# A change to a kernel

A Trainium2 kernel in Tile for eight cores. Each change is traced through the code before it is run; then its result is given, and at the end why.

## The inputs

From the reference program:

~~~python
D_MODEL = 1024
BATCH = 1
SEQ = 1024
DEPTH = 2
MIX_WIDTH = D_MODEL
LRU_WIDTH = MIX_WIDTH // 2
LRU_HEADS = 8
LRU_HEAD_DIM = LRU_WIDTH // LRU_HEADS
LRU_CONV_WIDTH = 4
LRU_C = 8.0
SB_HEADS = 8
SB_HEAD_DIM = (MIX_WIDTH - LRU_WIDTH) // SB_HEADS
SB_WIDTH = SB_HEADS * SB_HEAD_DIM
Q_BLOCK = 128
IN_PROJ_WIDTH = 2 * LRU_WIDTH + 3 * SB_WIDTH
CONF_WIDTH = D_MODEL
CONF_CONV_WIDTH = 31
D_FF = 4 * D_MODEL
RMS_EPS = 1e-6
LN_EPS = 1e-5
N_EVEN = (DEPTH + 1) // 2
N_ODD = DEPTH // 2
kernel_name = "hybrid_rglru_stickbreak_conformer_trunk"
~~~

The reference program's inputs, by name, type and shape, before any split over the cores:

~~~text
x: bfloat16 [1, 1024, 1024]
ev_norm_g: bfloat16 [1, 1024]
ev_w_in: bfloat16 [1, 1024, 2560]
ev_conv_w: bfloat16 [1, 4, 512]
ev_conv_b: bfloat16 [1, 512]
ev_gate_a_w: bfloat16 [1, 8, 64, 64]
ev_gate_a_b: bfloat16 [1, 512]
ev_gate_x_w: bfloat16 [1, 8, 64, 64]
ev_gate_x_b: bfloat16 [1, 512]
ev_lam: bfloat16 [1, 512]
ev_w_out: bfloat16 [1, 1024, 1024]
od_norm_g: bfloat16 [1, 1024]
od_pw1_w: bfloat16 [1, 1024, 2048]
od_pw1_b: bfloat16 [1, 2048]
od_dw_w: bfloat16 [1, 31, 1024]
od_dw_b: bfloat16 [1, 1024]
od_ln_g: bfloat16 [1, 1024]
od_ln_b: bfloat16 [1, 1024]
od_pw2_w: bfloat16 [1, 1024, 1024]
od_pw2_b: bfloat16 [1, 1024]
mlp_norm_g: bfloat16 [2, 1024]
mlp_w1: bfloat16 [2, 1024, 4096]
mlp_w2: bfloat16 [2, 4096, 1024]
final_g: bfloat16 [1024]
~~~

## The kernel

This version passes the check below.

~~~python
from concourse import mybir
import concourse.bass as bass
from concourse.kernels.custom_comms.mesh import tile_mesh_allgather_device, tile_mesh_alltoall_device
A8 = ("core_a", "core_b", "hbm")
RG = [list(range(8))]
AL = mybir.AluOpType
AF = mybir.ActivationFunctionType
AX = mybir.AxisListType
BF = mybir.dt.bfloat16
F32 = mybir.dt.float32
I32 = mybir.dt.int32
NEG = -30000.0
def input_shard_spec():
    return {
        "ev_conv_w": (None, None, A8), "ev_conv_b": (None, A8),
        "ev_gate_a_w": (None, A8, None, None), "ev_gate_x_w": (None, A8, None, None),
        "ev_gate_a_b": (None, A8), "ev_gate_x_b": (None, A8), "ev_lam": (None, A8),
        "od_dw_w": (None, None, A8), "od_dw_b": (None, A8),
        "mlp_w1": (None, None, A8), "mlp_w2": (None, A8, None),
    }
def kernel(tc, ins, outs):
    nc = tc.nc
    out = outs[0]
    V, S, T, G, D = nc.vector, nc.scalar, nc.tensor, nc.gpsimd, nc.sync
    pid = nc.partition_id()
    x = ins["x"][0]
    with tc.sbuf_pool(name="const", bufs=1) as cp, \
            tc.sbuf_pool(name="work", bufs=2) as wp, \
            tc.psum_pool(name="psum", bufs=1) as pp:
        def big(name):
            return pp.tile([128, 512], F32, name=name, tag="big", bufs=5)
        def small(shape, dt, name):
            return pp.tile(shape, dt, name=name, tag="small", bufs=2)
        def ct(shape, dt, name):
            return cp.tile(shape, dt, name=name)
        idb = ct([128, 128], BF, "idb")
        G.memset(idb[:], 0.0)
        G.affine_select(out=idb[:], in_=idb[:], compare_op=AL.not_equal, fill=1.0, base=0, pattern=[[-1, 128]], channel_multiplier=1)
        idf = ct([128, 128], F32, "idf")
        G.memset(idf[:], 0.0)
        G.affine_select(out=idf[:], in_=idf[:], compare_op=AL.not_equal, fill=1.0, base=0, pattern=[[-1, 128]], channel_multiplier=1)
        mhalf = ct([128, 4], F32, "mhalf")
        V.memset(mhalf[:], -0.5)
        ones = ct([128, 128], BF, "ones")
        V.memset(ones[:], 1.0)
        onesf = ct([128, 128], F32, "onesf")
        V.memset(onesf[:], 1.0)
        ones1k = ct([128, 128], BF, "ones1k")
        V.memset(ones1k[:], 1.0 / 1024)
        low = ct([128, 128], BF, "low")
        G.affine_select(out=low[:], in_=ones[:], compare_op=AL.is_gt, fill=0.0, base=0, pattern=[[-1, 128]], channel_multiplier=1)
        mneg = ct([128, 128], BF, "mneg")
        zero = ct([128, 128], BF, "zero")
        V.memset(zero[:], 0.0)
        G.affine_select(out=mneg[:], in_=zero[:], compare_op=AL.is_gt, fill=NEG, base=0, pattern=[[1, 128]], channel_multiplier=-1)
        xt = [wp.tile([128, 4, 1024], BF, name=f"xt{h}", tag="exB", bufs=2) for h in range(2)]
        def load_x(h):
            for j in range(4):
                r0 = 512 * h + 128 * j
                D.dma_start(out=xt[h][:, j, :], in_=x[r0:r0 + 128, :])
        rowg = ct([8, 128], BF, "rowg")
        rows = ct([8, 128], BF, "rows")
        V.memset(rows[:], 0.0)
        rowb = ct([96, 128], BF, "rowb")
        wi = cp.tile([128, 8, 5, 64], BF, name="wi", tag="wi")
        w_in = ins["ev_w_in"][0].rearrange("(k p) f -> p k f", p=128)
        D.dma_start(out=rowg[:], in_=ins["ev_norm_g"][0].rearrange("(k p) -> k p", p=128))
        load_x(0)
        for pos, seg in enumerate((1, 0, 2, 3, 4)):
            (S if pos < 2 else G).dma_start(out=wi[:, :, pos, :], in_=w_in[:, :, bass.ds(pid * 64 + 512 * seg, 64)])
        D.dma_start(out=rows[0:4, 0:64], in_=ins["ev_conv_w"][0])
        D.dma_start(out=rows[4:5, 0:64], in_=ins["ev_conv_b"][:, :])
        D.dma_start(out=rows[5:6, 0:64], in_=ins["ev_gate_a_b"][:, :])
        D.dma_start(out=rows[5:6, 64:128], in_=ins["ev_gate_x_b"][:, :])
        D.dma_start(out=rows[6:7, 0:64], in_=ins["ev_lam"][:, :])
        gw = ct([64, 128], BF, "gw")
        D.dma_start(out=gw[:, 0:64], in_=ins["ev_gate_a_w"][0, 0])
        D.dma_start(out=gw[:, 64:128], in_=ins["ev_gate_x_w"][0, 0])
        load_x(1)
        D.dma_start(out=rowb[0:1, :], in_=ins["od_pw1_b"][:, bass.ds(pid * 128, 128)])
        D.dma_start(out=rowb[1:2, :], in_=ins["od_pw1_b"][:, bass.ds(pid * 128 + 1024, 128)])
        D.dma_start(out=rowb[2:3, :], in_=ins["od_dw_b"][:, :])
        D.dma_start(out=rowb[3:34, :], in_=ins["od_dw_w"][0])
        gr = {"ev": 8}
        r0 = 34
        for nm, ap in (("m0", ins["mlp_norm_g"][0]), ("od", ins["od_norm_g"][0]),
                       ("m1", ins["mlp_norm_g"][1]), ("lg", ins["od_ln_g"][0]), ("lb", ins["od_ln_b"][0]),
                       ("pb", ins["od_pw2_b"][0]), ("fg", ins["final_g"])):
            D.dma_start(out=rowb[r0:r0 + 8, :], in_=ap.rearrange("(k p) -> k p", p=128))
            gr[nm] = 32 + r0
            r0 += 8
        wo = cp.tile([128, 8, 1024], BF, name="wo", tag="wo")
        for q in range(4):
            for hf in range(2):
                D.dma_start(out=wo[64 * hf:64 * hf + 64, 2 * q:2 * q + 2], in_=ins["ev_w_out"][0][512 * hf + 128 * q:512 * hf + 128 * q + 128, :].rearrange("(r p) f -> p r f", p=64))
        pw1 = ct([128, 8, 2, 128], BF, "pw1")
        pw2 = ct([128, 8, 1024], BF, "pw2")
        w1 = [ct([128, 8, 512], BF, "w1_0")]
        w2 = [ct([128, 4, 1024], BF, "w2_0")]
        def load_mlp(l):
            s1 = ins["mlp_w1"][l].rearrange("(k p) f -> p k f", p=128)
            s2 = ins["mlp_w2"][l].rearrange("(k p) f -> p k f", p=128)
            for q in range(4):
                D.dma_start(out=w1[l][:, 2 * q:2 * q + 2], in_=s1[:, 2 * q:2 * q + 2])
            for q in range(4):
                D.dma_start(out=w2[l][:, q:q + 1], in_=s2[:, q:q + 1])
        load_mlp(0)
        pw = ins["od_pw1_w"][0].rearrange("(k p) f -> p k f", p=128)
        for s in range(2):
            D.dma_start(out=pw1[:, :, s, :], in_=pw[:, :, bass.ds(pid * 128 + 1024 * s, 128)])
        p2 = ins["od_pw2_w"][0].rearrange("(k p) f -> p k f", p=128)
        for q in range(8):
            D.dma_start(out=pw2[:, q:q + 1], in_=p2[:, q:q + 1])
        vec = ct([128, 128], F32, "vec")
        warm = ct([1, 1], F32, "warm")
        S.activation(out=warm[:], in_=onesf[0:1, 0:1], func=AF.Square)
        gps = small([128, 8], BF, "gps")
        T.transpose(gps[:], rowg[:], idb[0:8, 0:8])
        V.tensor_copy(vec[:, 8:16], gps[:])
        def vec_early():
            vps = small([128, 8], BF, "vps")
            T.transpose(vps[:], rows[:], idb[0:8, 0:8])
            V.tensor_copy(vec[:, 0:8], vps[:])
        def rsqrt(v, shape, name):
            y = wp.tile(shape, F32, name=name + "y")
            t = wp.tile(shape, F32, name=name + "t")
            V.tensor_scalar(out=t[:].bitcast(I32), in0=v.bitcast(I32), scalar1=1, scalar2=None, op0=AL.logical_shift_right)
            V.tensor_scalar(out=y[:].bitcast(I32), in0=t[:].bitcast(I32), scalar1=-1.0, scalar2=1597463007.0, op0=AL.mult, op1=AL.add)
            for _ in range(2):
                V.tensor_tensor(out=t[:], in0=y[:], in1=y[:], op=AL.mult)
                V.scalar_tensor_tensor(out=t[:], in0=t[:], scalar=-0.5, in1=v, op0=AL.mult, op1=AL.mult)
                V.scalar_tensor_tensor(out=y[:], in0=t[:], scalar=1.5, in1=y[:], op0=AL.add, op1=AL.mult)
            return y
        wtap = ct([128, 32], BF, "wtap")
        V.memset(wtap[:, 31:32], 0.0)
        def vec_late():
            vps2 = small([128, 96], BF, "vps2")
            T.transpose(vps2[:, 0:90], rowb[0:90, :], idb[0:90, 0:90])
            V.tensor_copy(vec[:, 32:122], vps2[:, 0:90])
            V.tensor_scalar(out=bg2[:], in0=vc(33), scalar1=0.5, scalar2=None, op0=AL.mult)
        def vc(i, n=1):
            return vec[:, i:i + n]
        wprep = cp.tile([128, 4608], BF, name="wprep", tag="wprep")
        whi = wprep[:, 0:2560].rearrange("p (k s f) -> p k s f", k=8, s=5)
        wlo = wprep[:, 2560:4608].rearrange("p (k s f) -> p k s f", k=8, s=4)
        def w_hi(p0, p1, act, ks=range(8)):
            for k in ks:
                if act:
                    S.activation(out=whi[:, k, p0:p1], in_=wi[:, k, p0:p1], func=AF.Copy, scale=vc(8 + k))
                else:
                    V.tensor_scalar(out=whi[:, k, p0:p1], in0=wi[:, k, p0:p1], scalar1=vc(8 + k), scalar2=None, op0=AL.mult)
        def w_lo(p0, p1, eng):
            for k in range(8):
                eng.scalar_tensor_tensor(out=wlo[:, k, p0:p1], in0=wi[:, k, p0:p1], scalar=vc(8 + k), in1=whi[:, k, p0:p1], op0=AL.mult, op1=AL.subtract)
        c8 = ct([128, 4], F32, "c8")
        bg2 = ct([128, 1], F32, "bg2")
        def prep_c8():
            S.activation(out=c8[:, 0:1], in_=vc(6), func=AF.Softplus, scale=-1.0)
            V.tensor_scalar(out=c8[:, 1:2], in0=c8[:, 0:1], scalar1=4.0, scalar2=None, op0=AL.mult)
            V.tensor_scalar(out=c8[:, 2:3], in0=c8[:, 0:1], scalar1=-4.0, scalar2=None, op0=AL.mult)
            V.tensor_scalar(out=c8[:, 3:4], in0=vc(5), scalar1=0.5, scalar2=None, op0=AL.mult)
        xr = [ct([128, 8, 64], F32, f"xr{h}") for h in range(2)]
        xT = [wp.tile([128, 8, 512], BF, name=f"xT{h}", tag="exA", bufs=2) for h in range(2)]
        qT = [ct([64, 512], BF, f"qT{h}") for h in range(2)]
        kT = [ct([64, 512], BF, f"kT{h}") for h in range(2)]
        vt = [ct([128, 4, 64], BF, f"vt{h}") for h in range(2)]
        xe = [ct([128, 515], F32, f"xe{h}") for h in range(2)]
        V.memset(xe[0][:, 0:3], 0.0)
        hs = [ct([64, 512], F32, f"hs{h}") for h in range(2)]
        Y = [ct([128, 8, 64], BF, f"Y{h}") for h in range(2)]
        sss = {}
        def tr_x(h, j):
            tp = small([128, 8, 128], BF, "tp")
            for k in range(8):
                T.transpose(tp[:, k, :], xt[h][:, j, k * 128:(k + 1) * 128], idb[:])
            V.tensor_copy(xT[h][:, :, j * 128:(j + 1) * 128], tp[:])
        def stats(h, js=range(4)):
            ss = sss[h] = wp.tile([128, 4], F32, name="ss")
            for j in js:
                junk = wp.tile([128, 1024], BF, name="junk", tag="t2k", bufs=8)
                S.activation(out=junk[:], in_=xt[h][:, j, :], func=AF.Square, accum_out=ss[:, j:j + 1])
        def stats_pe(h, js):
            ss = sss[h]
            gm = small([128, 4, 128], F32, "gm")
            for j in js:
                c = slice(j * 128, (j + 1) * 128)
                for k in range(8):
                    T.matmul(gm[:, j, :], lhsT=xT[h][:, k, c], rhs=xT[h][:, k, c], start=(k == 0), stop=(k == 7))
            for j in js:
                junk = wp.tile([128, 128], F32, name="dgr", bufs=4)
                V.scalar_tensor_tensor(out=junk[:], in0=gm[:, j, :], scalar=1.0, in1=idf[:], op0=AL.mult, op1=AL.mult, accum_out=ss[:, j:j + 1])
        rss, rbs = {}, {}
        def rstd(h):
            ss = sss[h]
            G.tensor_scalar(out=ss[:], in0=ss[:], scalar1=1.0 / 1024, scalar2=1e-6, op0=AL.mult, op1=AL.add)
            rs = rss[h] = wp.tile([128, 4], F32, name="rs")
            G.tensor_tensor(out=rs[:], in0=ss[:], in1=mhalf[:], op=AL.pow)
            dgs4 = []
            for j in range(4):
                dg = wp.tile([128, 128], F32, name="dgr", bufs=4)
                V.tensor_scalar(out=dg[:], in0=idf[:], scalar1=rs[:, j:j + 1], scalar2=None, op0=AL.mult)
                dgs4.append(dg)
            yield
            rp = small([128, 512], F32, "rp")
            for j in range(4):
                T.matmul(rp[:, j * 128:(j + 1) * 128], lhsT=onesf[:], rhs=dgs4[j][:], start=True, stop=True)
            rbs[h] = wp.tile([128, 512], F32, name="rb", tag="rb", bufs=2)
            S.copy(rbs[h][:], rp[:])
        def two(h, name, s0):
            p = big(name)
            for i, w in enumerate((whi, wlo)):
                for k in range(8):
                    T.matmul(p[:], lhsT=w[:, k, s0:s0 + 2, :].rearrange("p a b -> p (a b)"), rhs=xT[h][:, k, :],
                             start=(i == 0 and k == 0), stop=(i == 1 and k == 7))
                yield p
        def proj_pr(h):
            for pr in two(h, "pr", 0):
                yield
            if h == 1:
                V.tensor_copy(xe[1][:, 0:3], xe[0][:, 512:515])
            V.tensor_tensor(out=xe[h][:, 3:515], in0=pr[:], in1=rbs[h][:], op=AL.mult)
        def proj_qkv(h):
            for qk in two(h, "qk", 2):
                yield
            rb = rbs[h]
            V.tensor_tensor(out=qT[h][:], in0=qk[0:64, :], in1=rb[0:64, :], op=AL.mult)
            V.tensor_tensor(out=kT[h][:], in0=qk[64:128, :], in1=rb[64:128, :], op=AL.mult)
            if h == 1:
                yield
            vp = small([128, 4, 64], F32, "vp")
            for j in range(4):
                for k in range(8):
                    T.matmul(vp[:, j, :], lhsT=xT[h][:, k, j * 128:(j + 1) * 128], rhs=whi[:, k, 4, :], start=(k == 0), stop=(k == 7))
            V.tensor_tensor(out=vt[h][:], in0=vp[:], in1=rss[h][:].unsqueeze(2).broadcast_to([128, 4, 64]), op=AL.mult)
            V.tensor_copy(xr[h][:], xT[h][:, :, bass.ds(pid * 64, 64)])
        xcs = {}
        def lru_conv(h):
            xc = xcs[h] = wp.tile([64, 512], F32, name="xcf", tag="t2k", bufs=8)
            V.tensor_scalar(out=xc[:], in0=xe[h][0:64, 0:512], scalar1=vec[0:64, 0:1], scalar2=vec[0:64, 4:5], op0=AL.mult, op1=AL.add)
            for k in range(1, 4):
                if k == 2:
                    yield
                V.scalar_tensor_tensor(out=xc[:], in0=xe[h][0:64, k:k + 512], scalar=vec[0:64, k:k + 1], in1=xc[:], op0=AL.mult, op1=AL.add)
            xb = xbs[h] = wp.tile([64, 512], BF, name="xcb", tag="t1k", bufs=4)
            V.tensor_copy(xb[:], xc[:])
        xbs = {}
        def lru_gate(h):
            gt = gts[h] = pp.tile([128, 512], F32, name="gt", tag="av", bufs=1)
            T.matmul(gt[:], lhsT=gw[:], rhs=xbs[h][:], start=True, stop=True)
        gts = {}
        ges = {}
        def lru_ge(h):
            ge = ges[h] = wp.tile([64, 512], F32, name="ge", tag="t2k", bufs=8)
            S.activation(out=ge[:], in_=xe[h][64:128, 3:515], func=AF.Gelu_apprx_tanh)
        def lru_a(h):
            xc, gt = xcs[h], gts[h]
            tr = wp.tile([64, 512], F32, name="tr", tag="t2k", bufs=8)
            S.activation(out=tr[:], in_=gt[0:64, :], func=AF.Tanh, scale=0.5, bias=c8[0:64, 3:4])
            th = wp.tile([64, 512], F32, name="th", tag="t2k", bufs=8)
            S.activation(out=th[:], in_=tr[:], func=AF.Tanh, scale=c8[0:64, 1:2], bias=c8[0:64, 1:2])
            a = wp.tile([64, 512], F32, name="a", tag="t2k", bufs=8)
            S.activation(out=a[:], in_=tr[:], func=AF.Exp, scale=c8[0:64, 2:3], bias=c8[0:64, 2:3])
            w = wp.tile([64, 512], F32, name="w", tag="t2k", bufs=8)
            V.tensor_tensor(out=w[:], in0=a[:], in1=a[:], op=AL.mult)
            V.scalar_tensor_tensor(out=w[:], in0=w[:], scalar=1.0, in1=th[:], op0=AL.add, op1=AL.mult)
            yield
            ti = wp.tile([64, 512], F32, name="ti", tag="t2k", bufs=8)
            S.activation(out=ti[:], in_=gt[64:128, :], func=AF.Tanh, scale=0.5, bias=c8[64:128, 3:4])
            V.scalar_tensor_tensor(out=ti[:], in0=ti[:], scalar=1.0, in1=xc[:], op0=AL.add, op1=AL.mult)
            yield
            S.activation(out=w[:], in_=w[:], func=AF.Sqrt, scale=0.25)
            V.tensor_tensor(out=w[:], in0=w[:], in1=ti[:], op=AL.mult)
            V.tensor_tensor_scan(out=hs[h][:], data0=a[:], data1=w[:], initial=0.0 if h == 0 else hs[0][:, 511:512], op0=AL.mult, op1=AL.add)
            if h == 1:
                lru_ge(h)
            V.tensor_tensor(out=Y[h][0:64].rearrange("p a b -> p (a b)"), in0=ges[h][:], in1=hs[h][:], op=AL.mult)
        def attn_a(h):
            nb = 4 * h + 4
            st = {}
            run = None
            for b in reversed(range(nb)):
                off = max(0, (b - 4 * h) * 128)
                wd = 512 - off
                z = big("z")
                diag = b >= 4 * h
                T.matmul(z[:, 0:wd], lhsT=kT[b // 4][:, (b % 4) * 128:(b % 4 + 1) * 128], rhs=qT[h][:, off:512], start=True, stop=not diag)
                if diag:
                    T.matmul(z[:, 0:128], lhsT=idb[:], rhs=mneg[:], start=False, stop=True)
                sp = wp.tile([128, 512], BF, name="sp", bufs=8)
                ls = wp.tile([128, 512], BF, name="ls", bufs=8)
                S.activation(out=sp[:, 0:wd], in_=z[:, 0:wd], func=AF.Softplus, scale=0.125)
                S.activation(out=ls[:, 0:wd], in_=z[:, 0:wd], func=AF.Softplus, scale=-0.125)
                st[b] = (off, sp, ls, run)
                sts[h] = st
                if b:
                    if run is None:
                        run = (sp, off)
                    else:
                        rt, ro = run
                        nr = wp.tile([128, 512], BF, name="nr", bufs=7)
                        V.tensor_tensor(out=nr[:, ro - off:wd], in0=sp[:, ro - off:wd], in1=rt[:, 0:512 - ro], op=AL.add)
                        if ro > off:
                            V.tensor_copy(nr[:, 0:ro - off], sp[:, 0:ro - off])
                        run = (nr, off)
                yield
            sts[h] = st
        sts = {}
        def attn_b(h, ahead):
            nb = 4 * h + 4
            st = sts[h]
            av = pp.tile([128, 512], F32, name="av", tag="av", bufs=1)
            ars = {}
            def head(b):
                off, sp, ls, run = st[b]
                wd = 512 - off
                ar = ars[b] = big("ar")
                T.matmul(ar[:, 0:wd], lhsT=idb[:], rhs=ls[:, 0:wd], start=True, stop=False)
                T.matmul(ar[:, 0:wd], lhsT=low[:], rhs=sp[:, 0:wd], start=False, stop=run is None)
                if run is not None:
                    rt, ro = run
                    T.matmul(ar[:, ro - off:wd], lhsT=ones[:], rhs=rt[:, 0:512 - ro], start=False, stop=True)
            for b in range(nb - 1, nb - 1 - ahead, -1):
                head(b)
            yield
            for b in reversed(range(nb)):
                off = st[b][0]
                wd = 512 - off
                wt = wp.tile([128, 512], BF, name="wt", tag="t1k", bufs=4)
                S.activation(out=wt[:, 0:wd], in_=ars.pop(b)[:, 0:wd], func=AF.Exp, scale=-1.0)
                if b >= ahead:
                    head(b - ahead)
                T.matmul(av[64:128, off:512], lhsT=vt[b // 4][:, b % 4, :], rhs=wt[:, 0:wd], start=(b == nb - 1), stop=(b == 0), skip_group_check=True)
                yield
            V.tensor_copy(Y[h][64:128].rearrange("p a b -> p (a b)"), av[64:128, :])
            yield
        yT = {}
        def mix_send(h):
            yT[h] = wp.tile([128, 8, 64], BF, name="yT")
            tile_mesh_alltoall_device(tc, yT[h][:], Y[h][:], replica_groups=RG)
        def mix_out(h):
            o = big("o")
            for m in range(8):
                for r in range(8):
                    T.matmul(o[:, m * 64:(m + 1) * 64], lhsT=wo[:, r, m * 128:(m + 1) * 128], rhs=yT[h][:, r, :], start=(r == 0), stop=(r == 7))
                if m == 3:
                    yield
            V.tensor_tensor(out=xr[h][:].rearrange("p a b -> p (a b)"), in0=xr[h][:].rearrange("p a b -> p (a b)"), in1=o[:], op=AL.add)
        def gb(nm):
            return vec[:, gr[nm]:gr[nm] + 8].unsqueeze(2).broadcast_to([128, 8, 64])
        def sumsq_bcast(h, name):
            sq = wp.tile([128, 8, 64], BF, name="sqs", tag="t1k", bufs=4)
            S.activation(out=sq[:], in_=xr[h][:], func=AF.Square)
            p = small([128, 64], F32, name)
            for m in range(8):
                T.matmul(p[:], lhsT=ones[:], rhs=sq[:, m, :], start=(m == 0), stop=(m == 7))
            return p
        def rstd_bcast(sq, eps, name):
            p = small([128, 64], F32, "ssc")
            for m in range(8):
                T.matmul(p[:], lhsT=ones1k[:], rhs=sq[:, m, :], start=(m == 0), stop=(m == 7))
            v = wp.tile([128, 64], F32, name="rv")
            V.tensor_scalar(out=v[:], in0=p[:], scalar1=eps, scalar2=None, op0=AL.add)
            return rsqrt(v[:], [128, 64], "rq")
        xas, r2s, rcvs = {}, {}, {}
        class Sends:
            def __init__(self, outs_, stream=None):
                self.cm = tc.collective(replica_groups=RG, shared_outs=outs_, sems=len(outs_), stream=stream)
                self.cc = self.cm.__enter__()
                self.n = 0
            def send(self, dst, src, **pat):
                sem = self.cc.sems[self.n]
                self.n += 1
                inc = self.cc.remote_dma_broadcast_einops(dst, src, remote_sem=sem, **pat)
                self.cc.wait_inc(sem, inc, acquire=[dst])
            def close(self):
                self.cm.__exit__(None, None, None)
        def mlp_send(h, l):
            xg = wp.tile([128, 8, 64], BF, name="xg")
            xa = xas[h] = wp.tile([128, 8, 8, 64], BF, name="xa", tag="exA", bufs=2)
            s = Sends([xa[:, 0:4], xa[:, 4:8]])
            for q in range(2):
                c = slice(4 * q, 4 * q + 4)
                V.tensor_tensor(out=xg[:, c], in0=xr[h][:, c], in1=gb("m%d" % l)[:, c], op=AL.mult)
                s.send(xa[:, c], xg[:, c], repeat="R p m f -> S p m R f")
            s.close()
        def mlp_stat(h):
            ssp = sumsq_bcast(h, "ssp")
            r2s[h] = wp.tile([128, 64], F32, name="r2")
            V.tensor_scalar(out=r2s[h][:], in0=ssp[:], scalar1=1.0 / 1024, scalar2=1e-6, op0=AL.mult, op1=AL.add)
            V.reciprocal(r2s[h][:], r2s[h][:])
        def mlp_mm(h, l, split=False):
            xa = xas[h]
            act = wp.tile([128, 4, 512], BF, name="act")
            dve = (h, l) == (0, 0)
            act_busy = [dve] * 3 + [False]
            for mt in range(4):
                p = big("p1")
                for k in range(8):
                    T.matmul(p[:], lhsT=w1[l][:, k, mt * 128:(mt + 1) * 128], rhs=xa[:, k].rearrange("p a b -> p (a b)"), start=(k == 0), stop=(k == 7))
                rl = wp.tile([128, 512], F32, name="rl", tag="t2k", bufs=8)
                if act_busy[mt]:
                    V.tensor_scalar(out=rl[:], in0=p[:], scalar1=0.0, scalar2=None, op0=AL.max)
                else:
                    S.activation(out=rl[:], in_=p[:], func=AF.Relu)
                V.tensor_tensor(out=act[:, mt, :], in0=rl[:], in1=rl[:], op=AL.mult)
                yield
            part = wp.tile([128, 8, 8, 64], BF, name="part", tag="exB", bufs=2)
            rcvs[h] = wp.tile([128, 8, 8, 64], BF, name="rcv", tag="exC", bufs=2)
            ps = {}
            def mm2(m, mts):
                if m not in ps:
                    ps[m] = big("p2")
                for mt in mts:
                    T.matmul(ps[m][:], lhsT=w2[l][:, mt, m * 128:(m + 1) * 128], rhs=act[:, mt, :], start=(mt == 0), stop=(mt == 3))
            mm2(0, range(3))
            mm2(1, range(3))
            for m in range(8):
                mm2(m, (3,) if m < 2 else range(4))
                p = ps.pop(m)
                dst = part[:, m].rearrange("p a b -> p (a b)")
                if m % 2:
                    V.tensor_copy(dst, p[:])
                else:
                    S.copy(dst, p[:])
                if split and m == 3:
                    s = Sends([rcvs[h][:, 0:4], rcvs[h][:, 4:8]])
                if split and m % 4 == 3:
                    s.send(rcvs[h][:, m - 3:m + 1], part[:, m - 3:m + 1], rearrange="R p m S f -> S p m R f")
                yield
            if split:
                s.close()
            else:
                tile_mesh_alltoall_device(tc, rcvs[h][:], part[:], "R p m S f -> S p m R f", replica_groups=RG)
        def mlp_fin(h, l):
            p = big("red")
            for r in range(8):
                T.matmul(p[:], lhsT=idb[:], rhs=rcvs[h][:, :, r, :], start=(r == 0), stop=(r == 7))
            red = wp.tile([128, 8, 64], F32, name="red", tag="t2k", bufs=8)
            V.tensor_tensor(out=red[:], in0=p[:].rearrange("p (a b) -> p a b", a=8), in1=r2s[h][:].unsqueeze(1).broadcast_to([128, 8, 64]), op=AL.mult)
            V.tensor_tensor(out=xr[h][:], in0=xr[h][:], in1=red[:], op=AL.add)
        U = {}
        def make_diags():
            idm = wp.tile([128, 64], BF, name="idm")
            wv = wp.tile([128, 16, 2], F32, name="wv")
            V.memset(wv[:, 15:16, :], 0.0)
            for q in range(2):
                s, o = slice(64 * q, 64 * q + 64), slice(64 - 64 * q, 128 - 64 * q)
                V.tensor_copy(idm[s, :], idb[s, s])
                V.tensor_scalar(out=wv[s, :, q], in0=vec[s, 35:66:2], scalar1=0.5, scalar2=None, op0=AL.mult)
                V.tensor_scalar(out=wv[o, 0:15, q], in0=vec[s, 36:66:2], scalar1=0.5, scalar2=None, op0=AL.mult)
            dgp = U["w"] = cp.tile([128, 2560], BF, name="dgp", tag="wi")[:, 0:2048].rearrange("p (a c i) -> p a c i", a=16, c=2)
            V.tensor_tensor(out=dgp.rearrange("p a c i -> p (a c) i"), in0=wv[:].rearrange("p a c -> p (a c)").unsqueeze(2).broadcast_to([128, 32, 64]),
                            in1=idm[:].unsqueeze(1).broadcast_to([128, 32, 64]), op=AL.mult)
        def make_u():
            Ut = cp.tile([128, 4608], BF, name="U", tag="wprep")
            for h in range(2):
                U[h] = [Ut[:, 1088 * h + 544 * c:1088 * h + 544 * c + 542] for c in range(2)]
                for c in range(2):
                    V.memset(U[h][c][64 - 64 * c:128 - 64 * c, 541:542], 0.0)
                    if h == 0:
                        V.memset(U[h][c][64 * c:64 * c + 64, 0:30], 0.0)
        uns = {}
        ras = {}
        def flat(t):
            return t[:].rearrange("p a b -> p (a b)")
        def conf_send(h):
            hb = wp.tile([128, 8, 64], BF, name="xg")
            V.tensor_tensor(out=hb[:], in0=xr[h][:], in1=gb("od"), op=AL.mult)
            xas[h] = wp.tile([128, 8, 8, 64], BF, name="xa", tag="exA", bufs=2)
            ras[h] = wp.tile([128, 8, 64], F32, name="ra", tag="rb", bufs=2)
            s = Sends([xas[h][:], ras[h][:]])
            s.send(xas[h][:], hb[:], repeat="R p m f -> S p m R f")
            return s
        def conf_stat(h, s):
            sq = wp.tile([128, 8, 64], BF, name="sqs", tag="t1k", bufs=4)
            S.activation(out=sq[:], in_=xr[h][:], func=AF.Square)
            rq = rstd_bcast(sq, 1e-6, "rp")
            s.send(ras[h][:], rq[:], repeat="R p f -> S p R f")
            s.close()
        def conf_mm(h):
            xa, ra = xas[h], ras[h]
            pg, pa = big("pg"), big("pa")
            for s, p in ((1, pg), (0, pa)):
                for k in range(8):
                    T.matmul(p[:], lhsT=pw1[:, k, s, :], rhs=xa[:, k].rearrange("p a b -> p (a b)"), start=(k == 0), stop=(k == 7))
                if s:
                    yield
            tg = wp.tile([128, 512], F32, name="ctg", tag="t2k", bufs=8)
            V.tensor_tensor(out=tg[:], in0=pg[:], in1=flat(ra), op=AL.mult)
            S.activation(out=tg[:], in_=tg[:], func=AF.Tanh, scale=0.5, bias=bg2[:])
            yield
            V.tensor_scalar(out=tg[:], in0=tg[:], scalar1=1.0, scalar2=None, op0=AL.add)
            ua = wp.tile([128, 512], F32, name="cua", tag="t2k", bufs=8)
            V.tensor_tensor(out=ua[:], in0=pa[:], in1=flat(ra), op=AL.mult)
            for c in range(2):
                s, o = slice(64 * c, 64 * c + 64), slice(64 - 64 * c, 128 - 64 * c)
                if h == 1:
                    V.tensor_copy(U[1][c][s, 0:30], U[0][c][s, 512:542])
                V.scalar_tensor_tensor(out=U[h][c][s, 30:542], in0=ua[s, :], scalar=vec[s, 32:33], in1=tg[s, :], op0=AL.add, op1=AL.mult)
                if c:
                    V.tensor_copy(U[h][c][o, 0:541], U[h][c][s, 1:542])
                else:
                    S.copy(U[h][c][o, 0:541], U[h][c][s, 1:542])
            yield
            p = big("cc")
            for a in range(16):
                for c in range(2):
                    T.matmul(p[64 * c:64 * c + 64, :], lhsT=U["w"][:, a, c, :], rhs=U[h][c][:, 2 * a:2 * a + 512], start=(a == 0), stop=(a == 15), skip_group_check=True)
                if a % 4 == 3 and a < 15:
                    yield
            uc = wp.tile([128, 8, 64], BF, name="uc")
            S.activation(out=flat(uc), in_=p[:], func=AF.Identity, bias=vc(34))
            uns[h] = wp.tile([128, 8, 64], BF, name="un")
            tile_mesh_alltoall_device(tc, uns[h][:], uc[:], replica_groups=RG, stream="cv")
        def conf_fin(h):
            un = uns[h]
            V.tensor_tensor(out=xr[h][:], in0=xr[h][:], in1=gb("pb"), op=AL.add)
            mp = small([128, 64], F32, "mp")
            for m in range(8):
                T.matmul(mp[:], lhsT=ones1k[:], rhs=un[:, m, :], start=(m == 0), stop=(m == 7))
            xc = wp.tile([128, 8, 64], F32, name="xc2", tag="t2k", bufs=8)
            V.tensor_tensor(out=xc[:], in0=un[:], in1=mp[:].unsqueeze(1).broadcast_to([128, 8, 64]), op=AL.subtract)
            sq = wp.tile([128, 8, 64], BF, name="sqs", tag="t1k", bufs=4)
            S.activation(out=sq[:], in_=xc[:], func=AF.Square)
            yield
            rq = rstd_bcast(sq, 1e-5, "rp")
            y = wp.tile([128, 8, 64], BF, name="y2", tag="t1k", bufs=4)
            for q in range(2):
                V.tensor_tensor(out=xc[:, 4 * q:4 * q + 4], in0=xc[:, 4 * q:4 * q + 4], in1=rq[:].unsqueeze(1).broadcast_to([128, 4, 64]), op=AL.mult)
                for m in range(4 * q, 4 * q + 4):
                    S.activation(out=y[:, m, :], in_=xc[:, m, :], func=AF.Silu, scale=vc(gr["lg"] + m), bias=vc(gr["lb"] + m))
            yield
            o = big("o")
            for r in range(8):
                for m in range(8):
                    T.matmul(o[:, m * 64:(m + 1) * 64], lhsT=pw2[:, r, m * 128:(m + 1) * 128], rhs=y[:, r, :], start=(r == 0 and m == 0), stop=(r == 7), skip_group_check=True)
            V.tensor_tensor(out=flat(xr[h]), in0=flat(xr[h]), in1=o[:], op=AL.add)
            yield
        def fin_q(h, q):
            c = slice(4 * q, 4 * q + 4)
            p = big("red")
            for r in range(8):
                T.matmul(p[:, 0:256], lhsT=idb[:], rhs=rcvs[h][:, c, r, :], start=(r == 0), stop=(r == 7))
            red = wp.tile([128, 4, 64], F32, name="redq", tag="t2k", bufs=8)
            V.tensor_tensor(out=red[:], in0=p[:, 0:256].rearrange("p (a b) -> p a b", a=4), in1=r2s[h][:].unsqueeze(1).broadcast_to([128, 4, 64]), op=AL.mult)
            V.tensor_tensor(out=xr[h][:, c], in0=xr[h][:, c], in1=red[:], op=AL.add)
            sq = wp.tile([128, 4, 64], BF, name="sqq", tag="t1k", bufs=4)
            S.activation(out=sq[:], in_=xr[h][:, c], func=AF.Square)
            hb = wp.tile([128, 4, 64], BF, name="hbq", tag="t1k", bufs=4)
            V.tensor_tensor(out=hb[:], in0=xr[h][:, c], in1=gb("fg")[:, c], op=AL.mult)
            yield sq
            fp = small([128, 2, 128], BF, "fp")
            for m in range(4):
                o = 64 * (m // 2)
                T.transpose(fp[o:o + 64, m % 2, :], hb[:, m, :], idb[:])
            yield fp
        def fin_r(sqs):
            p = big("ssf")
            for o in (0, 64):
                for i in range(8):
                    T.matmul(p[o:o + 64, 0:1], lhsT=sqs[i // 4][:, i % 4, :], rhs=ones1k[:, 0:1], start=(i == 0), stop=(i == 7))
            v = wp.tile([128, 1], F32, name="rvf")
            V.tensor_scalar(out=v[:], in0=p[:, 0:1], scalar1=1e-6, scalar2=None, op0=AL.add)
            G.tensor_tensor(out=v[:], in0=v[:], in1=mhalf[:, 0:1], op=AL.pow)
            return v
        def fin_out(h, fps, v):
            fa = wp.tile([128, 2, 8, 256], BF, name="faq", tag="exC", bufs=2)
            fos = []
            for q in range(2):
                fo = wp.tile([128, 256], BF, name="foq", tag="t1k", bufs=4)
                if q:
                    S.activation(out=fo[:], in_=fps[q][:].rearrange("p a b -> p (a b)"), func=AF.Copy, scale=v[:])
                else:
                    V.tensor_scalar(out=fo[:], in0=fps[q][:].rearrange("p a b -> p (a b)"), scalar1=v[:], scalar2=None, op0=AL.mult)
                fos.append(fo)
            s = Sends([fa[:, 0], fa[:, 1]])
            for q in range(2):
                s.send(fa[:, q], fos[q][:], repeat="R p f -> S p R f")
            s.close()
            for q in range(2):
                for o in range(2):
                    (D if o else S).dma_start(out=out[0][512 * h:512 * h + 512, 512 * q + 256 * o:512 * q + 256 * o + 256].rearrange("(r p) f -> p r f", p=64), in_=fa[64 * o:64 * o + 64, q])
        def final(h):
            sq = wp.tile([128, 8, 64], BF, name="sqs", tag="t1k", bufs=4)
            S.activation(out=sq[:], in_=xr[h][:], func=AF.Square)
            rp = rstd_bcast(sq, 1e-6, "rp")
            xg = wp.tile([128, 8, 64], F32, name="xgf", tag="t2k", bufs=8)
            V.tensor_tensor(out=xg[:], in0=xr[h][:], in1=gb("fg"), op=AL.mult)
            hb = wp.tile([128, 8, 64], BF, name="xg", tag="t1k", bufs=4)
            V.tensor_tensor(out=hb[:], in0=xg[:], in1=rp[:].unsqueeze(1).broadcast_to([128, 8, 64]), op=AL.mult)
            yield
            fo = wp.tile([128, 512], BF, name="fo", tag="t1k", bufs=4)
            fp = small([128, 4, 128], BF, "fp")
            for m in range(8):
                q = 64 * (m // 4)
                T.transpose(fp[q:q + 64, m % 4, :], hb[:, m, :], idb[:])
            V.tensor_copy(fo[:], fp[:].rearrange("p a b -> p (a b)"))
            fa = wp.tile([128, 8, 512], BF, name="fa", tag="exA", bufs=2)
            tile_mesh_allgather_device(tc, fa[:], fo[:], "R p f -> S p R f", replica_groups=RG)
            yield
            for q in range(2):
                G.dma_start(out=out[0][512 * h:512 * h + 512, 512 * q:512 * q + 512].rearrange("(r p) f -> p r f", p=64), in_=fa[64 * q:64 * q + 64])
        def run(g, n=100):
            for _ in range(n):
                if next(g, run) is run:
                    return
        def mix2(a, b, na, nb):
            while True:
                for _ in range(na):
                    if next(a, run) is run:
                        return
                run(b, nb)
        E = mybir.EngineType
        with tc.manual_schedule(engines={E.Activation, E.DVE, E.PE, E.Pool}):
            stats(0)
            tr_x(0, 0)
            tr_x(0, 1)
            w_hi(0, 2, False)
            tr_x(0, 2)
            w_hi(2, 4, True)
            tr_x(0, 3)
            rs0 = rstd(0)
            next(rs0)
            w_lo(0, 2, V)
            w_lo(2, 4, V)
            pr = proj_pr(0)
            next(pr)
            run(rs0)
            w_hi(4, 5, True)
            run(pr)
            lru_ge(0)
            vec_early()
            stats(1, (0, 1))
            qkv = proj_qkv(0)
            next(qkv)
            run(lru_conv(0))
            run(qkv)
            lru_gate(0)
            prep_c8()
            aa = attn_a(0)
            run(aa, 2)
            tr_x(1, 0)
            run(aa)
            tr_x(1, 1)
            tr_x(1, 2)
            tr_x(1, 3)
            ab = attn_b(0, 4)
            next(ab)
            stats_pe(1, (2, 3))
            la0 = lru_a(0)
            next(la0)
            rs1 = rstd(1)
            next(rs1)
            qkv = proj_qkv(1)
            next(qkv)
            run(ab, 4)
            next(la0)
            run(ab)
            run(la0)
            mix_send(0)
            run(rs1)
            next(qkv)
            next(qkv)
            vec_late()
            pr = proj_pr(1)
            next(pr)
            make_diags()
            aa = attn_a(1)
            run(aa, 4)
            run(mix_out(0))
            mlp_send(0, 0)
            run(aa, 2)
            run(pr)
            lc = lru_conv(1)
            run(lc)
            run(aa)
            run(qkv)
            make_u()
            mlp_stat(0)
            ab = attn_b(1, 4)
            mm = mlp_mm(0, 0)
            next(ab)
            lru_gate(1)
            la1 = lru_a(1)
            next(la1)
            run(mm, 1)
            run(ab, 3)
            next(la1)
            run(mm, 1)
            run(ab, 3)
            run(mm, 1)
            run(ab)
            run(la1)
            mix_send(1)
            run(mm, 1)
            run(mm, 1)
            run(mix_out(1))
            mlp_send(1, 0)
            S.activation(out=warm[:], in_=onesf[0:1, 0:1], func=AF.Silu)
            run(mm, 4)
            mlp_stat(1)
            run(mm)
            wl1 = cp.tile([128, 8192], BF, name="wl1", tag="wo")
            w1.append(wl1[:, 0:4096].rearrange("p (k f) -> p k f", k=8))
            w2.append(wl1[:, 4096:8192].rearrange("p (k f) -> p k f", k=4))
            load_mlp(1)
            mm = mlp_mm(1, 0)
            run(mm, 3)
            mlp_fin(0, 0)
            cs = conf_send(0)
            run(mm, 1)
            conf_stat(0, cs)
            run(mm)
            c0 = conf_mm(0)
            run(c0, 3)
            mlp_fin(1, 0)
            cs = conf_send(1)
            run(c0, 2)
            conf_stat(1, cs)
            run(c0)
            c1 = conf_mm(1)
            f0 = conf_fin(0)
            run(c1, 1)
            run(f0, 1)
            run(c1, 2)
            run(f0, 1)
            run(c1, 3)
            run(f0)
            mlp_send(0, 1)
            run(c1)
            mlp_stat(0)
            mm = mlp_mm(0, 1)
            f1 = conf_fin(1)
            run(mm, 1)
            run(f1, 1)
            run(mm, 3)
            run(f1, 1)
            run(mm, 2)
            run(f1)
            mlp_send(1, 1)
            run(mm, 2)
            mlp_stat(1)
            run(mm)
            mm = mlp_mm(1, 1, True)
            run(mm, 2)
            mlp_fin(0, 1)
            run(mm, 2)
            fg = final(0)
            next(fg)
            run(mm, 1)
            next(fg)
            run(mm)
            run(fg)
            q0, q1 = fin_q(1, 0), fin_q(1, 1)
            s0 = next(q0)
            fp0 = next(q0)
            s1 = next(q1)
            v = fin_r((s0, s1))
            fp1 = next(q1)
            fin_out(1, (fp0, fp1), v)
~~~

## The check

Each version is built for the chip and then run in the instruction-level simulator with its race detector on. The run must end, and the outputs must be finite and agree with the reference within bounds. A version can fail by a data race, a semaphore race, a deadlock, NaN or inf, wrong values, a read of memory that it has not written, or a refusal by the build. The simulator fills memory that was never written with NaN and refuses most reads of bytes that still belong to an earlier tile. Tile gives a tile its slot at its first write; tiles of one tag take their slots in the order in which the code first writes them, while other ready work may be reordered; a deadlock over slots is found when the kernel is built.

## Change 1, to the kernel above

~~~diff
--- before.py
+++ after.py
@@ -392,11 +392,13 @@
             xa = xas[h]
             act = wp.tile([128, 4, 512], BF, name="act")
             dve = (h, l) == (0, 0)
-            act_busy = [dve] * 3 + [False]
+            act_busy = [dve] * 2 + [False] * 2
             for mt in range(4):
                 p = big("p1")
                 for k in range(8):
                     T.matmul(p[:], lhsT=w1[l][:, k, mt * 128:(mt + 1) * 128], rhs=xa[:, k].rearrange("p a b -> p (a b)"), start=(k == 0), stop=(k == 7))
+                if dve:
+                    yield
                 rl = wp.tile([128, 512], F32, name="rl", tag="t2k", bufs=8)
                 if act_busy[mt]:
                     V.tensor_scalar(out=rl[:], in0=p[:], scalar1=0.0, scalar2=None, op0=AL.max)
@@ -677,21 +679,24 @@
             run(qkv)
             make_u()
             mlp_stat(0)
+            mm = mlp_mm(0, 0)
+            run(mm, 1)
+            lru_gate(1)
             ab = attn_b(1, 4)
-            mm = mlp_mm(0, 0)
             next(ab)
-            lru_gate(1)
+            run(mm, 1)
+            run(mm, 1)
             la1 = lru_a(1)
             next(la1)
-            run(mm, 1)
-            run(ab, 3)
+            run(ab, 5)
             next(la1)
             run(mm, 1)
-            run(ab, 3)
-            run(mm, 1)
             run(ab)
+            run(mm, 1)
             run(la1)
             mix_send(1)
+            run(mm, 2)
+            run(mm, 1)
             run(mm, 1)
             run(mm, 1)
             run(mix_out(1))
~~~

### Trace

1. The diff, hunk by hunk.
 - `act_busy`: for (h, l) = (0, 0), tile mt=2 is evacuated by Activation instead of DVE. It touches `p1` (tag "big", 5 banks) and `rl` (tag "t2k", 8 slots).
 - `if dve: yield`: for (0, 0) only, each mt trip now has two yields, one between the matmuls and the evacuation.
 - Schedule: `mm` starts before `lru_gate(1)` and `attn_b(1, 4)`. Two `run(mm, 1)` follow `next(ab)`. `run(ab, 5)` replaces `run(ab, 3)` between the two `next(la1)` calls. More `run(mm, ...)` calls follow `mix_send(1)`. This touches tags "big", "av" (1 bank) and "t1k" (4 slots).

2. Does the new yield count still carry `mm` through its stages? The yields go: matmul 0, evacuate 0, matmul 1, evacuate 1, matmul 2, evacuate 2, matmul 3, evacuate 3, then m=0..7.
 The calls before `run(la1)` take five: matmul 0, evacuate 0, matmul 1, evacuate 1, matmul 2. After `mix_send(1)`, `run(mm, 2)` takes evacuate 2 and matmul 3, then single runs take evacuate 3, m=0 and m=1. `run(mm, 4)` takes m=2..5, and the final `run(mm)` ends it. The other three `mlp_mm` calls have `dve` False and keep their old yields. No trip is lost.

3. Do the five "big" banks suffice? `run(mm, 1)` holds one `p1`, and `next(ab)` issues `head(7)` to `head(4)`, giving 1 + 4 = 5. The next `run(mm, 1)` evacuates `p1` on DVE through `V.tensor_scalar(out=rl[:], in0=p[:], ...)`, which frees a bank for mt=1, so the total is 5 again. During `run(ab, 5)`, trip b=7 reads `ar7` in the Exp and then `head(3)` takes its bank. Each trip frees one bank before it takes one, so this fits.

4. Is Activation's evacuation of mt=2 legal? `S.activation(out=rl[:], in_=p[:], func=AF.Relu)` reads PSUM and writes SBUF, which the Trainium skill's PSUM page permits to ScalarE. The result is the same max with 0. No fault here.

5. Who owns the single "av" bank? `gt` of `lru_gate(1)` is first written before `next(ab)`. The `av` tile of `attn_b(1, 4)` shares the tag with bufs=1, and its first write is the trip b=7 matmul `T.matmul(av[64:128, off:512], ...)`. That matmul must wait until every reader of `gt` is done.
 The readers are `tr` (`in_=gt[0:64, :]`), issued by the first `next(la1)`, and `ti` (`in_=gt[64:128, :]`), issued only by the second.

6. What stands on Activation between `tr` and `ti`? Previously it was three trips of `ab`; now it is five. `nb` is 8, so those are b=7, 6, 5, 4, 3. Each writes `wt = wp.tile([128, 512], BF, name="wt", tag="t1k", bufs=4)` by an Exp, and each `wt` is released only by its own `av` matmul.
 - Trips 7, 6, 5, 4 read `ar7`..`ar4`, issued by `next(ab)`, and fill all four "t1k" slots at most.
 - Trip 3 reads `ar3`. `head(3)` stands before the b=7 `av` matmul on PE, so its input can arrive. Its output needs a fifth "t1k" slot.

7. Could a slot come free another way? The earlier "t1k" tiles (`xcb` of `lru_conv(1)`, `sqs` of `mlp_stat(0)`) have their readers issued already, so they free their slots to the first four `wt`. The fifth needs one of those four released, and the oldest reader is the b=7 `av` matmul.

8. Following the wait: the Exp of b=3 on Activation waits for the b=7 `av` matmul on PE. That matmul waits for `gt` to be released by `ti` on Activation. `ti` stands behind the Exp of b=3. The code runs under `tc.manual_schedule(engines={E.Activation, E.DVE, E.PE, E.Pool})`, so these engines are taken to keep the written order. Activation's queue is strict FIFO by the Trainium skill's TensorE page, and PE's matmuls keep program order. The cycle is closed.

9. Why did the earlier order not meet this? Three trips used three `wt` slots out of four, after which `ti` was issued and `gt` was released. With five trips the excess is one slot.

10. The remaining part of the schedule: `run(la1)` comes after `run(ab)` and after the copy into `Y[1][64:128]`, and `mix_send(1)` follows both halves of `Y[1]`. No new fault there.

11. Weighing: the fault is a slot cycle through "t1k" and "av" that does not depend on timing, provided the manual order is held. It is found when slots are assigned, before any value is computed. A pass would require `ti` to be moved ahead of the fifth Exp, which the manual schedule on Activation speaks against. The forecast is a deadlock reported by the build.

Verdict before the run: it deadlocks (chance of passing: 4 in 100).

### Result

The version deadlocked.

~~~text
concourse.bass_interp.DeadlockException: Deadlock detected!
Tile wl1_1144 (needed by I-1145, InstDMACopy from kernel.py::104) is waiting for a slot of tag 'wo' of pool 'const' (bufs=1); all of that tag's slots are held by wo_176.
Tile av_876 (needed by I-919, InstMatmult from kernel.py::332) is waiting for a slot of tag 'av' (without tag= or offset=, a tile's tag is its name) of pool 'psum' (bufs=1); all of that tag's slots are held by gt_874.
Tile wt_941 (needed by I-942, InstActivation from kernel.py::329) is waiting for a slot of tag 't1k' of pool 'work' (bufs=4); all of that tag's slots are held by wt_913, wt_920, wt_927, wt_934.
If the tiles on a line above must be live at the same time, raise bufs= for their tag or give some of them another tag.
Core 0, ins I-923, InstMatmult from kernel.py::317 deadlocked waiting for instruction I-919, InstMatmult from kernel.py::332 to start in instruction I-923
Core 0, ins I-924, InstMatmult from kernel.py::318 deadlocked waiting for instruction I-923, InstMatmult from kernel.py::317 to start in instruction I-924
Core 0, ins I-925, InstMatmult from kernel.py::321 deadlocked waiting for instruction I-924, InstMatmult from kernel.py::318 to start in instruction I-925
Core 0, ins I-926, InstMatmult from kernel.py::332 deadlocked waiting for instruction I-919, InstMatmult from kernel.py::332 to start in instruction I-926
Core 0, ins I-926, InstMatmult from kernel.py::332 deadlocked waiting for instruction I-925, InstMatmult from kernel.py::321 to start in instruction I-926
Core 0, ins I-930, InstMatmult from kernel.py::317 deadlocked waiting for instruction I-923, InstMatmult from kernel.py::317 to start in instruction I-930
Core 0, ins I-930, InstMatmult from kernel.py::317 deadlocked waiting for instruction I-926, InstMatmult from kernel.py::332 to start in instruction I-930
[cut]
~~~

## Trying a fix

Steps 6 to 8 found this: I-942, the fifth Exp, lacks wt_941's slot, held by wt_913, wt_920, wt_927 and wt_934, while I-919 lacks av_876's, held by gt_874. The wl1_1144 line is likely a consequence. The repair must issue `ti` before the fifth Exp.

~~~diff
--- before.py
+++ after.py
@@ -689,5 +689,5 @@
             la1 = lru_a(1)
             next(la1)
-            run(ab, 5)
+            run(ab, 4)
             next(la1)
             run(mm, 1)
~~~

Four Exps take exactly the four "t1k" slots, and `ti` follows them, so `gt` is released and the b=7 `av` matmul can run. The later `run(ab)` takes trip b=3 and the rest. "big" stays at five: one `p1` and four `ar`. "t2k" holds `xcf`, `tr`, `th`, `a`, `w` and `ti`, besides one `rl` at a time and later `ge`, within eight. The `mm` yields are unchanged. The zero slack in "t1k" and a fault hidden later in the moved stages are the remaining risks. Chance of passing: 91 in 100.

The patched version passed the check.

The run confirms that four trips before `ti` let the order be built and the outputs pass; it was not run on a chip. The patch cures the fault, giving up one trip of `ab` ahead of `ti` and keeping the other hunks, none proven alone. The cause's "must issue `ti` before the fifth Exp" is too strong: a fifth "t1k" slot, or `gt` outside the "av" tag, would also open the cycle. A tag of its own for `gt` would need a ninth PSUM bank, though, since "big", "small" and "av" already take 5 + 2 + 1 of the eight. No other place needs mending.

## Why change 1 failed

The rule comes from the code: `bufs`, the tags and the written order under `tc.manual_schedule`. While `gt` holds the one "av" slot, no more `wt` may be first written ahead of `ti` than "t1k" has slots. Before the change, `run(ab, 3)` stood between the two `next(la1)` calls, so three `wt` left one slot spare.

On a chip. The build stops while the instructions are being ordered, so no program exists and nothing reaches a chip.

The trace in hindsight. Steps 5, 6 and 8 decided it and hold: the owner of "av", the fifth `wt`, and the closed cycle.

Step 8 rested on an assumption, that the engines under `tc.manual_schedule` "are taken to keep the written order". The message agrees with it, since the fifth `wt` waits although moving `ti` forward would have freed a slot. That also settles step 11's condition.

The patched version moves one trip behind `ti` and passes, which fits step 9's count of one slot in excess. It also ran the yields of step 2 and the "big" count of step 3 without a second fault.

The trace did not list the wait on tag `wo`. It is a follow-on: `mix_out(1)`, a reader of `wo`, comes later, and the wait is gone with the cycle.

To carry over. When a change lengthens a run of one generator between two steps of another under a manual schedule, count the tiles of each shared tag first written in that run against `bufs`. Check whether their release needs a slot that only the later step gives back.
